# A change to a kernel

A Trainium2 kernel in Tile. Each change is traced through the code before it is run; then its result is given, and at the end why.

## The inputs

From the reference program:

~~~python
D_MODEL = 1024
BATCH = 1
SEQ = 256
DEPTH = 2
MEM_LEN = 256
SB_HEADS = 8
SB_HEAD_DIM = 64
SB_WIDTH = SB_HEADS * SB_HEAD_DIM
SB_BLOCK = 128
GDN_HEADS = 4
GDN_HEAD_DIM = 128
GDN_WIDTH = GDN_HEADS * GDN_HEAD_DIM
GDN_CHUNK = 64
CONV_WIDTH = 4
MIX_WIDTH = SB_WIDTH + GDN_WIDTH
OFF_SB = 3 * SB_WIDTH
OFF_GQKV = OFF_SB + 3 * GDN_WIDTH
OFF_GZ = OFF_GQKV + GDN_WIDTH
OFF_GA = OFF_GZ + GDN_HEADS
N_IN = OFF_GA + GDN_HEADS
XATTN_HEADS = 4
XATTN_HEAD_DIM = D_MODEL // XATTN_HEADS
D_FF = 2816
RMS_EPS = 1e-6
L2_EPS = 1e-6
F32 = jnp.float32
HEAD_DIM = 64
ROPE_DIM = HEAD_DIM // 4
ROPE_THETA = 500000.0
Q_BLOCK = 128
NEG_INF = -1e30
POS_BIG = 1e30
MOBA_HEADS = 6
MOBA_BLOCK = 256
MOBA_TOPK = 3
NSA_HEADS = 4
NSA_CMP_LEN = 32
NSA_CMP_STRIDE = 16
NSA_CMP_HIDDEN = 4 * HEAD_DIM
NSA_SLC_BLOCK = 64
NSA_SLC_TOPN = 16
NSA_WINDOW = 512
FOX_HEADS = 6
N_BRANCH = 3
MOBA_W = MOBA_HEADS * HEAD_DIM
NSA_W = NSA_HEADS * HEAD_DIM
FOX_W = FOX_HEADS * HEAD_DIM
def setup_inputs(seed=0):
    out = dict(first_inputs(seed))
    for name, value in second_inputs(seed + 1).items():
        if name != "x":
            out[name + "_2"] = value
    return out
def setup_inputs(seed=0):
    import zlib
    import numpy as np
    out = dict(_drawn_inputs(seed))
    spreads = {}
    factors = {'ffn1_norm': 4.082,
     'sb_out_norm': 3.547,
     'gdn_out_norm': 5.709,
     'xattn_norm': 8.0,
     'mem_norm': 8.0,
     'ffn2_norm': 6.21,
     'norm_g_2': 6.303,
     'b_gate_2': 8.0,
     'moba_qk_g_2': 8.0,
     'nsa_q_g_2': 8.0,
     'nsa_k_g_2': 8.0,
     'fox_qk_g_2': 8.0,
     'cmp_pe_2': 4.578}
    for name, (base, spread) in spreads.items():
        noise = np.random.default_rng([zlib.crc32(name.encode()), seed]).standard_normal(out[name].shape)
        drawn = base * np.exp(spread * noise) if base else spread * noise
        out[name] = jnp.asarray(drawn.astype(out[name].dtype))
    for name, factor in factors.items():
        out[name] = (out[name] * factor).astype(out[name].dtype)
    return out
~~~

## The kernel

This version passes the check below. Parts that the changes do not touch are left out, as marked.

~~~python
import heapq
from contextlib import ExitStack
import numpy as np
import concourse.bass as bass
import concourse.tile as tile
from concourse import mybir
from concourse._compat import with_exitstack
F32 = mybir.dt.float32
F32R = mybir.dt.float32r
BF = mybir.dt.bfloat16
AF = mybir.ActivationFunctionType
OP = mybir.AluOpType
AX = mybir.AxisListType
P = 128
# ... lines 15 to 20 left out
NCMP = 15
# ... lines 22 to 25 left out
LAY = "fv fq fk fz FA kv U mq h mk h mv h mz MA h nq CA h nz NA h g00 h g01 h g02 g10 g11"
# ... lines 27 to 32 left out
    at, out = 0, []
# ... lines 34 to 37 left out
(C_ID, C_G, C_EARLY, C_LTN, C_ONEN, C_BT, C_BO, C_H0, C_H1, C_TRI, C_ONE, C_I64, C_MS, C_NI, C_OFF, C_SBN, C_CAN, C_COS,
 C_SIN, C_CM, C_CN, C_CC, C_CS, C_CW, C_PE, C_AL, C_DT, C_BF, C_BG, C_I2, C_QG, C_W) = _columns(
    P, P, 0, P, P, P, P, P, P, P, P, 64, 64, 64, 6 * 64, P, P, 32, 32, 30, 30, 16, 16, 96, 64, 8, 8, 12, 48, 16, 14)
def shape_constants():
# ... lines 42 to 47 left out
    same = (p // 64) == (f // 64)
# ... lines 49 to 71 left out
    end = 16 * np.arange(NCMP) + 31
# ... lines 73 to 81 left out
    c[:2 * NCMP, C_I2:C_I2 + NCMP] = p[:2 * NCMP] % NCMP == np.arange(NCMP)[None, :]
    c[:NCMP, C_CC:C_CC + 16] = co
    c[:NCMP, C_CS:C_CS + 16] = si
# ... lines 85 to 151 left out
        self.at = at
# ... lines 153 to 269 left out
def kernel_body(ctx: ExitStack, tc: tile.TileContext, a, out):
# ... lines 271 to 274 left out
    V, A, G = Lazy(ck, "V", nc.vector, 0.15), Lazy(ck, "A", nc.scalar, 0.2), Lazy(ck, "G", nc.gpsimd, 0.2)
    const = ctx.enter_context(tc.tile_pool(name="const", bufs=1))
    res = ctx.enter_context(tc.tile_pool(name="res", bufs=1))
    wraw = ctx.enter_context(tc.tile_pool(name="wraw", bufs=3))
    wspl = ctx.enter_context(tc.tile_pool(name="wspl", bufs=4))
    xtp = ctx.enter_context(tc.tile_pool(name="xtp", bufs=2))
    b4 = ctx.enter_context(tc.tile_pool(name="b4", bufs=12))
    b2 = ctx.enter_context(tc.tile_pool(name="b2", bufs=12))
# ... lines 283 to 286 left out
    pso = ctx.enter_context(tc.tile_pool(name="pso", bufs=1, space=PS))
# ... lines 288 to 290 left out
    def k2(shape, nm, dt=F32):
        return b2.tile(shape, dt, tag="k2", name=nm)
    def small(nm, shape, bufs=2):
        return sm.tile(list(shape), F32, tag="s_" + nm, name=nm, bufs=bufs)
    slots = {"a": (psa, [0.0] * 4), "x": (psx, [0.0] * 2), "t": (pst, [0.0]), "o": (pso, [0.0])}
    def take(tag, shape, nm):
        pool, free = slots[tag]
        while not free:
            yield 0.2
        t = free.pop(free.index(min(free)))
        yield Wait(t)
        return pool.tile(shape, F32, tag=tag, name=nm)
# ... lines 303 to 321 left out
    def mm(o, lhsT, rhs, start=True, stop=True, skip=False):
        n = rhs.free_size()
        c = max(n, lhsT.free_size()) * (1 if lhsT.dtype in (F32R, BF) else 4) / 2400.0 + 0.002
        return Op(ck, "T", T.matmul, (), dict(out=o, lhsT=lhsT, rhs=rhs, start=start, stop=stop, skip_group_check=skip),
                  c, 0.2)
    def tr(o, i):
        m = i.shape[0]
        return Op(ck, "T", T.transpose, (o, i, ident[:m, :m]), {}, 0.11, 0.2)
    hT = res.tile([P, 8, S], F32, name="hT")
    cst = const.tile([P, C_W], F32, name="cst")
    load(cst[:, :C_EARLY], a["cst"][:, :C_EARLY])
# ... lines 333 to 337 left out
    def C(o, n=P):
        return cst[:, o:o + n]
# ... lines 340 to 356 left out
    def late_constants():
        load(cst[:, C_EARLY:], a["cst"][:, C_EARLY:])
# ... lines 359 to 402 left out
                t = self.raw_t[i] = wraw.tile([P, 4, 512], F32, tag="raw", name="raw")
# ... lines 404 to 421 left out
                hi = wspl.tile([P, 2, 512], F32R, tag="wh", name="wh")
# ... lines 423 to 428 left out
        def take(self, spec):
            w, k0, nk, n0, n = spec
            for b in blocks([spec]):
                for s0 in range(0, b[2], 2):
                    j = self.at
                    i, ss, sn, _ = self.subs[j]
                    assert self.raws[i][1:] == b[1:] and ss == s0
                    ck.wait(self.ready[j])
                    hi, lo = self.sub_t.pop(j)
                    self.at += 1
                    for c in range(sn):
                        yield b[1] - k0 + s0 + c, hi[:, c, :n], lo[:, c, :n]
                    self.free_at["sub", j] = ck.now + 0.2
                    ck.finish(self.used[j])
# ... lines 443 to 453 left out
        yield V.tensor_tensor(o_l, src, o_h.bitcast(F32), op=OP.subtract)
# ... lines 455 to 459 left out
    def gained_split(dst, c, t, src, gcols, n, bank):
        ts = slice(t * P, (t + 1) * P)
# ... lines 462 to 473 left out
    def mm3(o, xh, xl, wh, wl, first, last):
        for lhs, rhs, a0, a1 in ((xh, wh, first, False), (xh, wl, False, False), (xl, wh, False, last)):
            dense(mm(o, lhs, rhs, a0, a1))
    def lin(get_x, w, n0, n, done):
        spec = (w, 0, 8, n0, n)
        def body(wt):
            x = get_x()
            ps = [ps_a("pp") for t in range(2)]
            for c, wh, wl in wt.take(spec):
                xh, xl = x.part(c)
                for t in range(2):
                    ts = slice(t * P, (t + 1) * P)
# ... lines 486 to 488 left out
    def chunk_T(ps, n, wh, wl, xh, xl, first, last):
        for j in range(n // P):
            js = slice(j * P, (j + 1) * P)
            o = ps[j // 2][:, j % 2, :]
            for lhs, rhs, a0, a1 in ((wh, xh, first and j % 2 == 0, False), (wh, xl, False, False), (wl, xh, False, last)):
                dense(mm(o, lhs[:, js], rhs, a0, a1, skip=True))
# ... lines 495 to 506 left out
    def lin_halves(get_x, w, done, tokens=False):
        specs = [(w, 4 * kh, 4, n * 512, 512) for kh in range(2) for n in range(2)]
        def body(wt):
            x = get_x()
            ps = [[ps_a("pp") for t in range(2)] if tokens else banks_T(512) for n in range(2)]
            for kh in range(2):
                for n in range(2):
                    for c, wh, wl in wt.take(specs[2 * kh + n]):
                        c += 4 * kh
                        xh, xl = x.part(c)
                        if tokens:
                            for t in range(2):
                                ts = slice(t * P, (t + 1) * P)
# ... lines 520 to 539 left out
    def token_sums(accs):
        n = len(accs)
        ps = yield from take("x", [P, n, 2], "ssq")
        for i in range(n):
            for t in range(2):
                yield mm(ps[:, i, t:t + 1], accs[i][:, t * P:(t + 1) * P], one1)
# ... lines 546 to 552 left out
    def spread(r):
        ps = yield from take("x", [P, S], "rb")
        for t in range(2):
            yield mm(ps[:, t * P:(t + 1) * P], r[:, t:t + 1].to_broadcast([P, P]), ident)
# ... lines 557 to 629 left out
    def wide(rb):
        return rb[:, None, :].to_broadcast([P, 2, S])
    def to_h(scale, nxt, nx=None):
        def done(n, ps):
            def run():
                if nx is not None:
                    rb = yield from nx.scale_b()
                for i in range(2):
                    b = 2 * n + i
                    hs = hT[:, 2 * b:2 * b + 2, :]
                    if nx is None:
                        yield V.scalar_tensor_tensor(hs, ps[i], scale, hs, op0=OP.mult, op1=OP.add)
                        give("a")
                    else:
# ... lines 644 to 646 left out
                        yield V.tensor_tensor(hs, hs, d, op=OP.add)
# ... lines 648 to 650 left out
    def ffn(nx, w_in, w_out, nxt, between=None):
        act = Blocks()
        def block(n0, n):
# ... lines 654 to 664 left out
            def up(ps):
                mk = k4 if nk == 4 else k2
                blk = Xt(ck, mk([P, nk, S], "ah", F32R), mk([P, nk, S], "al", F32R))
                def run(i):
                    yield st["gate"]
                    sg = st["sg"][i]
                    cs = slice(2 * i, 2 * i + 2)
# ... lines 672 to 688 left out
    def mixer(nx, l, nxt, mem):
        w = a["w_in"][l]
        st = {}
# ... lines 692 to 715 left out
        halves = [slice(0, 64), slice(64, P)]
        def gz_done(half):
            def done(ps):
                def run():
# ... lines 720 to 726 left out
                    for t in range(2):
                        if half:
                            yield V.tensor_scalar(tmp[:, t, :], ps[t][:, 256:264], rs[:, t:t + 1], None, op0=OP.mult)
                        for hf, r in enumerate(halves):
                            for h, q in enumerate(halves):
                                yield A.activation(st["gz"][q, 2 * t + hf, half, :], ps[t][r, h * P:(h + 1) * P], AF.Silu,
                                                   scale=rs[r, t:t + 1])
                        give("a")
                    if half:
                        for hf, r in enumerate(halves):
                            for h, q in enumerate(halves):
                                yield V.tensor_copy(st["ab"][q, :, hf::2, :].rearrange("p a t j -> p t a j"),
# ... lines 739 to 775 left out
        def bu(v):
            return v[:, :, None].to_broadcast([P, 8, 64])
        def bc(o):
            return cst[:, None, o:o + 64].to_broadcast([P, 8, 64])
        def pair(x, u):
            return x[:, u % 2, u // 2].rearrange("p h q -> p (h q)")
        def gdn():
            ab = st["ab"]
            xg = small("xg", (P, 4, 2))
            yield V.tensor_tensor(xg, ab[:, 0], dtb[:, l, None, :].to_broadcast([P, 4, 2]), op=OP.add)
# ... lines 786 to 794 left out
            def ktrans():
                sq = k2([P, P], "ksq")
                for t in range(2):
                    us = slice(4 * t, 4 * t + 4)
                    pt = yield from take("x", [P, 4, P], "pt")
                    for u in range(4):
                        yield tr(pt[:, u, :], pair(ckk, 4 * t + u))
# ... lines 802 to 809 left out
            for u in range(8):
                yield mm(qs[:, u:u + 1], pair(sq, u), one1)
# ... lines 812 to 826 left out
            yield V.scalar_tensor_tensor(g, g, -1.0, ea[:, None, :].to_broadcast([P, 4, 2]), op0=OP.mult, op1=OP.mult)
            g8 = g.rearrange("p c j -> p (c j)")
            for i, cc in enumerate((C_BT, C_BO, C_H0, C_H1)):
                yield mm(qs[:, 8 + 8 * i:16 + 8 * i], C(cc), g8)
# ... lines 831 to 849 left out
            for u in range(8):
                for hf, r in enumerate(halves):
                    yield mm(gr[r, u, :], g8[r, u:u + 1].to_broadcast([64, 64]), cst[r, C_BT + 64 * hf:C_BT + 64 * hf + 64])
# ... lines 853 to 858 left out
            def bh(v, us):
                return v[:, us, None].to_broadcast([P, 4, P])
# ... lines 861 to 874 left out
            for i, (rhs, fac, dst) in enumerate(((ckk, rrb, B), (cq, rk, qk))):
                kp = yield from take("t", [P, 8, 64], "kp")
                for u in range(8):
                    for h, r in enumerate(halves):
                        x = (slice(None), u % 2, u // 2, h)
                        yield mm(kp[r, u, :], ckk[x], rhs[x])
# ... lines 881 to 890 left out
            def vtrans():
                for t in range(2):
                    us = slice(4 * t, 4 * t + 4)
                    pt = yield from take("x", [P, 4, P], "pt")
                    for u in range(4):
                        yield tr(pt[:, u, :], pair(cv, 4 * t + u))
# ... lines 897 to 900 left out
            for lev in range(1, 6):
                mp = yield from take("t", [P, 8, 64], "mp")
                for u in range(8):
                    for r in halves:
                        yield mm(mp[r, u, :], B[r, u, :], Dm[r, u, :])
# ... lines 906 to 909 left out
                for u in range(8):
                    for r in halves:
                        yield mm(ep[r, u, :], M[r, u, :], E[r, u, :])
# ... lines 913 to 923 left out
            for ci in range(4):
                t, hf = divmod(ci, 2)
                us = slice(2 * ci, 2 * ci + 2)
                if hf == 0:
                    o3 = k2([P, 4, P], "go")
                o = o3[:, 2 * hf:2 * hf + 2, :]
                def b2(v):
                    return v[:, us, None].to_broadcast([P, 2, P])
                pp = yield from take("x", [P, 2, 2, P], "p1")
                X = vs[:, us, :]
                if ci:
                    kS = yield from take("t", [P, 2, P], "kS")
                    X = k2([P, 2, P], "X")
                    for j, h in both:
                        yield mm(kS[halves[h], j, :], ckk[:, j, ci, h], St[:, 2 * j + h, :])
# ... lines 939 to 944 left out
                for j, h in both:
                    r = halves[h]
                    yield mm(vp[r, j, :], E[r, 2 * ci + j, :], X[r, j, :])
# ... lines 948 to 950 left out
                if ci:
                    for j, h in both:
                        yield mm(pp[halves[h], 1, j, :], cq[:, j, ci, h], St[:, 2 * j + h, :])
                if ci < 3:
# ... lines 955 to 957 left out
                    for j, h in both:
                        r = halves[h]
                        yield mm(sp[h][:, j, :], kend[r, 2 * ci + j, :], vn[r, j, :])
# ... lines 961 to 971 left out
                for j, h in both:
                    r = halves[h]
                    yield mm(pp[r, 0, j, :], qk[r, 2 * ci + j, :], vn[r, j, :])
# ... lines 975 to 980 left out
                if hf:
# ... lines 982 to 984 left out
        def gdn_out(t, o3):
# ... lines 986 to 996 left out
            yield V.tensor_tensor(o3, o3, ss[:, :, None].to_broadcast([P, 4, P]), op=OP.mult)
            pt = yield from take("t", [P, 4, P], "pt")
            for hd in range(4):
                yield tr(pt[:, hd, :], o3[:, hd, :])
            g = gain("gdn_out_norm", l, 1)
            parts = [(*(x[:, 4:8, t * P + 64 * hf:t * P + 64 * hf + 64] for x in (st["cat"].hi, st["cat"].lo)),
                      pt[:, 2 * hf:2 * hf + 2, :].rearrange("p j (h c) -> p (j h) c", h=2)) for hf in range(2)]
# ... lines 1004 to 1008 left out
        def sb():
# ... lines 1010 to 1013 left out
            def head(i):
                k, q = kT[i // 4][:, i % 4, :], qT[:, i // 2, :]
                z = yield from take("x", [P, 384], "z")
                yield mm(z[:, 0:256], k[:, 0:P], q, True, False, True)
                yield mm(z[:, 256:384], k[:, P:S], q[:, P:S], False, False, True)
                yield mm(z.rearrange("p (b t) -> p b t", t=P)[:, 0::2, :], idb, sbn[:, None, :].to_broadcast([P, 2, P]),
# ... lines 1020 to 1031 left out
            for i in range(9):
                if i < 8:
                    yield heads[i]
                    z, eh, el = es.pop(i)
                    for x in (eh, el):
                        yield mm(z[:, P:256], tri[:, 1], x[:, 256:384], False, False, True)
                        yield mm(z, tri[:, 0], x, False, x is el, True)
# ... lines 1039 to 1045 left out
                if i:
                    hd = i - 1
                    p = ps.pop(hd)
                    vc = slice(hd * 64, hd * 64 + 64)
# ... lines 1050 to 1052 left out
                    yield mm(po[:, 0, k, :], p[:, 0:P], sbv[:, 0, vc])
                    yield mm(po[:, 1, k, :], p[:, P:S], sbv[:, 0, vc], True, False)
                    yield mm(po[:, 1, k, :], p[:, S:384], sbv[:, 1, vc], False, True)
                    if k == 3:
# ... lines 1057 to 1063 left out
                        yield V.tensor_tensor(on.rearrange("p t (h d) -> p (t h) d", d=64), pf,
                                        ss[:, :, None].to_broadcast([P, 8, 64]), op=OP.mult)
# ... lines 1066 to 1069 left out
        def sb_out(on, c0):
            for t in range(2):
                pt = yield from take("x", [P, 2, P], "pt")
                for c in range(2):
                    yield tr(pt[:, c, :], on[:, t, c * P:(c + 1) * P])
                yield from gained_split(st["cat"], c0, t, pt, gain("sb_out_norm", l, 4)[:, c0:c0 + 2], 2, "x")
        at = {"c": 0, "g": 0, "s": 0, "m": 0}
# ... lines 1077 to 1092 left out
    def mem_prep(mem, l):
        def prep():
# ... lines 1095 to 1102 left out
            def run():
# ... lines 1104 to 1109 left out
                for t in range(2):
                    yield V.tensor_scalar(m[t], m[t], rs[:, t:t + 1], None, op0=OP.mult)
                    for n in range(2):
                        pt = yield from take("x", [P, 4, P], "pt")
                        for j in range(4):
                            yield tr(pt[:, j, :], m[t][:, (4 * n + j) * P:(4 * n + j + 1) * P])
# ... lines 1116 to 1147 left out
    def cross_attention(nx, l, nxt, mem):
        st = {"q": [None, None], "qf": [None, None], "hf": [None] * 4}
        def begin():
            st["o"] = xt_tiles("xo")
            st["qf"] = [ck.flag() for g in range(2)]
            st["hf"] = [ck.flag() for hd in range(4)]
            st["o"].ready = {c: st["hf"][c // 2] for c in range(8)}
# ... lines 1155 to 1167 left out
        def attend():
# ... lines 1169 to 1176 left out
            for i in range(len(units) + 1):
                if i < len(units):
# ... lines 1179 to 1182 left out
                    for d in range(2):
                        yield mm(s, qT[:, 2 * (hd % 2) + d, t * P:(t + 1) * P], memk[:, 2 * hd + d, :], d == 0, d == 1)
# ... lines 1185 to 1191 left out
                if i:
# ... lines 1193 to 1197 left out
                    for m in range(2):
                        yield tr(pt[:, m, :], p[:, m * P:(m + 1) * P])
# ... lines 1200 to 1206 left out
        def values(hd, pT):
# ... lines 1208 to 1210 left out
            for d in range(2):
                for m in range(2):
                    yield mm(po[:, d, :], memv[:, m, (2 * hd + d) * P:(2 * hd + d + 1) * P], pT[:, m, :], m == 0, m == 1)
            os = slice(2 * hd, 2 * hd + 2)
# ... lines 1215 to 1217 left out
            ck.finish(st["hf"][hd])
# ... lines 1219 to 1228 left out
    def layer2(nx, l, nxt):
        w = a["w_in_2"][l]
        st = {}
# ... lines 1232 to 1238 left out
        def setup():
            st["rsh_p"] = ck.spawn(halved())
            g16 = small("g16", (P, 5, 16), 1)
            st["kg"] = small("kg", (NCMP, 1, 64), 1)
# ... lines 1243 to 1246 left out
            load(st["kg"], bass.AP(tensor=src.tensor, offset=src.offset, ap=[[0, NCMP], [64, 1], [1, 64]]))
            def run():
                rt = st["rt"] = small("rt", (P, 2, 2, 5, 16), 1)
                for t in range(2):
                    co, si = cst[:, C_COS + 16 * t:C_COS + 16 * t + 16], cst[:, C_SIN + 16 * t:C_SIN + 16 * t + 16]
                    yield V.tensor_tensor(rt[:, t, 0], g16, co[:, None, :].to_broadcast([P, 5, 16]), op=OP.mult)
                    for d in (0, 8):
                        yield V.tensor_tensor(rt[:, t, 1, :, d:d + 8], g16[:, :, 8 - d:16 - d],
                                              si[:, None, d:d + 8].to_broadcast([P, 5, 8]), op=OP.mult)
            st["rt_p"] = ck.spawn(run(), 2)
        call(setup)
        def rotate(x, t, i, n=1):
# ... lines 1259 to 1261 left out
            yield from rope(x, co.to_broadcast(shape) if n == 1 else co, si.to_broadcast(shape) if n == 1 else si)
        def qgain(i, rows=P):
            return cst[:rows, C_QG + 7 * l + i:C_QG + 7 * l + i + 1]
# ... lines 1265 to 1267 left out
        def fv_done(ps):
            def run():
# ... lines 1270 to 1285 left out
                cp = yield from take("t", [P, 2, 6], "cum")
                yield mm(cp[:, 0, :], C(C_TRI), lf[:, 0, :])
                yield mm(cp[:, 1, :], C(C_ONE), lf[:, 0, :], True, False)
                yield mm(cp[:, 1, :], C(C_TRI), lf[:, 1, :], False, True)
                cs = st["cs"] = small("cs", (P, 2, 2, 6), 1)
                yield V.tensor_copy(cs[:, 0], cp)
                yield V.tensor_scalar(cs[:, 1], cp, -1.0, None, op0=OP.mult)
                give("t")
            st["cs_p"] = ck.spawn(run())
        def head_norm(ps, nh, eighth):
# ... lines 1296 to 1309 left out
            return q, [ss[:, t, :, None].to_broadcast([P, nh, 64]) for t in range(2)]
        def fox_done(i):
            def done(ps):
                def run():
# ... lines 1314 to 1317 left out
                    for t in range(2):
# ... lines 1319 to 1322 left out
                        for h0 in range(0, 6, 3):
                            pt = yield from take("t", [66, 3, P], "pt")
                            for j in range(3):
                                yield tr(pt[:, j, :], qa[:, h0 + j, :])
# ... lines 1327 to 1330 left out
        def qk_done(nm, nh, gi, eighth, put):
            def done(ps):
                def run():
                    q, f = yield from head_norm(ps, nh, eighth)
                    for t in range(2):
# ... lines 1336 to 1338 left out
                        for j in range(nh // 2):
                            yield tr(pt[:, j, :], q[t][:, 2 * j:2 * j + 2, :].rearrange("p h d -> p (h d)"))
# ... lines 1341 to 1344 left out
        halves = (slice(0, 64), slice(64, 128))
# ... lines 1346 to 1358 left out
        def put_stacked(t, pt, g):
            if t == 0:
                st["nq"] = k4([P, 4, S], "nq", F32R)
            ts = slice(t * P, (t + 1) * P)
            for i, h in enumerate(halves):
                yield A.activation(st["nq"][h, i::2, ts], pt[h], AF.Copy, scale=g[h])
            for i, h in enumerate(halves):
                yield V.scalar_tensor_tensor(st["nq"][halves[1 - i], i::2, ts], pt[h], g[h], st["nq"][h, i::2, ts].bitcast(F32),
                                             op0=OP.mult, op1=OP.subtract)
        def gate_done(nm, n):
            def done(ps):
                def run():
                    yield from scales()
                    o = st[nm] = (k2 if n == 256 else k4)([P, 2, n], nm)
                    ths = []
                    for t in range(2):
                        th = k2([P, n], "th")
                        ths.append(th)
                        yield A.activation(th, ps[t], AF.Tanh, scale=st["rsh"][:, t:t + 1])
                        yield A.activation(o[:, t, :], ps[t], AF.Copy, scale=st["rsh"][:, t:t + 1])
                        give("a")
                    for t in range(2):
                        yield V.scalar_tensor_tensor(o[:, t, :], ths[t], 1.0, o[:, t, :], op0=OP.add, op1=OP.mult)
                st[nm + "_p"] = ck.spawn(run())
            return done
        def kv_done(ps):
            def run():
                r = yield from scales()
                kv = [k2([P, 4, 2, 64], "kv") for t in range(2)]
                ngt = st["ng"] = small("ngt", (P, 2, 4, 3), 1)
                vcat = st["vcat"] = k2([P, 2, 2, 2, 64], "vcat", F32R)
                ks = k2([P, 2, 2, 64], "ks")
                sq = k2([P, 2, 2, 64], "kssq")
                ss = small("hss", (P, 2, 6))
                for t in range(2):
                    rt = r[:, t:t + 1]
                    yield V.tensor_scalar(ngt[:, t].rearrange("p h c -> p (h c)"), ps[t][:, 384:396],
                                          st["rsh"][:, t:t + 1], None, op0=OP.mult)
                    yield A.activation(kv[t][:, 0:2], ps[t][:, 0:128].rearrange("p (a d) -> p a d", a=2)[:, :, None, :]
                                       .to_broadcast([P, 2, 2, 64]), AF.Copy, scale=rt)
                    p4 = ps[t][:, 128:384].rearrange("p (a b d) -> p a b d", a=2, b=2)
                    yield from split_scaled(vcat[:, t, :, 0, :], vcat[:, t, :, 1, :], p4[:, :, 1, :], rt)
                    yield A.activation(ks[:, t], p4[:, :, 0, :], AF.Copy, scale=rt)
                    give("a")
                yield A.activation(ngt, ngt, AF.Tanh)
                yield A.activation(sq, ks, AF.Square)
                yield V.tensor_reduce(ss[:, :, 0:2], sq, axis=AX.X, op=OP.add)
                yield V.tensor_scalar(ss[:, :, 0:2], ss[:, :, 0:2], 1.0 / 64, EPS, op0=OP.mult, op1=OP.add)
                yield G.tensor_tensor(ss[:, :, 0:2], ss[:, :, 0:2], hpow[:, 0:4].rearrange("p (t h) -> p t h", t=2), op=OP.pow)
                yield V.tensor_scalar(ngt, ngt, 0.5, 0.5, op0=OP.mult, op1=OP.add)
                for i in range(2):
                    pt = yield from take("t", [P, 2, P], "pt")
                    for t in range(2):
                        yield tr(pt[:, t, :], kv[t][:, i].rearrange("p b d -> p (b d)"))
                    f = k2([P, 16, NCMP], "ft")
                    src = pt.rearrange("p t q -> p (t q)")
                    po = (l * 2 + i) * 16
                    for par in range(2):
                        q = slice(64 * par, 64 * par + 64)
                        yield V.tensor_tensor(f[q], _win(src[q], par, NCMP),
                                              pcol[q, po:po + 16, None].to_broadcast([64, 16, NCMP]), op=OP.add)
                    give("t")
                    fs = st["f", i] = k2([P, 16, 2, NCMP], "fs", F32R)
                    yield A.activation(fs[:, :, 0, :], f, AF.Copy)
                    yield V.tensor_tensor(fs[:, :, 1, :], f, fs[:, :, 0, :].bitcast(F32), op=OP.subtract)
                    ck.finish(st["f_p", i])
                kh, kl = st["kT"] = [k2([P, 2, S], "kvT", F32R) for i in range(2)]
                for t in range(2):
                    yield V.tensor_tensor(ks[:, t], ks[:, t], ss[:, t, 0:2, None].to_broadcast([P, 2, 64]), op=OP.mult)
                    yield from rotate(ks[:, t], t, 3, 2)
                    yield V.tensor_copy(kv[t][:, 2:4], ks[:, t, :, None, :].to_broadcast([P, 2, 2, 64]))
                for i in range(2):
                    pt = yield from take("t", [P, 2, P], "pt")
                    for t in range(2):
                        yield tr(pt[:, t, :], kv[t][:, 2 + i].rearrange("p b d -> p (b d)"))
                    yield from split_scaled(kh[:, i, :], kl[:, i, :], pt.rearrange("p t q -> p (t q)"), qgain(5 + i))
                    give("t")
            st["cmp_p"] = ck.flag()
            for i in range(2):
                st["f_p", i] = ck.flag()
                for part in range(HID):
                    st["hd_p", i, part] = ck.flag()
            st["kc_p"] = ck.spawn(compress())
            st["kv_p"] = ck.spawn(run())
        def hidden(i, part):
            n = 16 // HID
            spec = (a["cmp_w1_2"][l, i], n * part, n, 0, 256)
            def body(wt):
                ps = ps_a("hp")
                for c, wh, wl in wt.take(spec):
                    ck.wait(st["f_p", i])
                    x = st["f", i][:, n * part + c].rearrange("p a n -> p (a n)")
                    dense(mm(ps[:2 * NCMP, 0:256], x, wh, c == 0, False))
# ... lines 1452 to 1470 stand in the diff
            for i in range(2):
                t = small("w2t", (P, 2, 64))
                load(t, a["cmp_w2_2"][l, i].rearrange("(c p) d -> p c d", p=P))
                w2.append(t)
            for i in range(2):
# ... lines 1476 to 1490 stand in the diff
            ss = small("kcss", (NCMP, 1), 1)
            yield V.tensor_tensor(sq, k1, k1, op=OP.mult)
            yield V.tensor_reduce(ss, sq, axis=AX.X, op=OP.add)
            yield from inv_sqrt(ss, ss, 1, 64)
            yield V.tensor_scalar(k1, k1, ss, None, op0=OP.mult)
            yield V.tensor_tensor(k1, k1, st["kg"], op=OP.mult)
            yield from rope(k1, cst[:NCMP, None, C_CC:C_CC + 16], cst[:NCMP, None, C_CS:C_CS + 16])
            yield V.tensor_copy(kc[:, 1, :], kc[:, 0, :])
            pt = yield from take("t", [P, NCMP], "pt")
            yield tr(pt, kc.rearrange("n a d -> n (a d)"))
            yield A.activation(kcT[:, 0, 0:NCMP], pt, AF.Copy)
            yield V.tensor_tensor(kcT[:, 1, 0:NCMP], pt, kcT[:, 0, 0:NCMP].bitcast(F32), op=OP.subtract)
            give("t")
            ck.finish(st["cmp_p"])
        def cmp_attend():
            yield st["cmp_p"]
# ... lines 1507 to 1519 stand in the diff
                yield V.tensor_tensor(pcm, pcm, mx[:, :, None].to_broadcast([P, 4, NCMP]), op=OP.subtract)
                yield A.activation(pcm, pcm, AF.Exp)
                sums = small("nsum", (P, 4))
                yield V.tensor_reduce(sums, pcm, axis=AX.X, op=OP.add)
# ... lines 1524 to 1538 stand in the diff
        def causal(units, group, scores_of, v_of, finish):
            n = len(units)
            ps, pTs, ends, sums = {}, {}, [], {}
            scored, turned, used = ([ck.flag() for u in units] for k in range(3))
            def scores(i0):
                for i in range(i0, n, 2):
                    if i > AHEAD:
                        yield turned[i - AHEAD - 1]
                    t, ix = units[i]
                    w_, m = P * (t + 1), len(ix)
                    s = yield from take("x", [P, m, w_], "s")
                    for op in scores_of(s, t, ix):
                        yield op
                    yield mm(s[:, :, t * P:w_], idb, can[:, None, :].to_broadcast([P, m, P]), False, True, True)
                    mx = small("mx", (P, 4), 4)
                    yield V.tensor_reduce(mx[:, :m], s, axis=AX.X, op=OP.max, negate=True)
                    p = ps[i] = k2([P, m, w_], "p")
                    su = sums[i] = small("sums", (P, 4), 4)
                    for g in range(m):
                        yield A.activation(p[:, g, :], s[:, g, :], AF.Exp, bias=mx[:, g:g + 1], accum_out=su[:, g:g + 1])
                    give("x")
                    ck.finish(scored[i])
            def turns():
                for i in range(n):
                    if i > 1:
                        yield used[i - 2]
                    t, ix = units[i]
                    m = len(ix) * (t + 1)
                    yield scored[i]
                    pt = yield from take("t", [P, m, P], "pt")
                    p = ps.pop(i).rearrange("p g (j q) -> p (g j) q", q=P)
                    for j in range(m):
                        yield tr(pt[:, j, :], p[:, j, :])
                    del p
                    hi, lo = pTs[i] = [k2([P, m, P], "pT", F32R) for k in range(2)]
                    yield A.copy(hi, pt)
                    yield V.tensor_tensor(lo, pt, hi.bitcast(F32), op=OP.subtract)
                    give("t")
                    ck.finish(turned[i])
            for k in range(2):
                ck.spawn(scores(k), PR_ATT)
            ck.spawn(turns(), PR_ATT)
            for i in range(n):
                t, ix = units[i]
                yield turned[i]
                if i == 0 or group[i] != group[i - 1]:
                    po = yield from take("o", [P, 4, 2, 64], "po")
                    g0, heads, parts = 0, [], []
                hi, lo = pTs.pop(i)
                for g, x in enumerate(ix):
                    for j in range(t + 1):
                        v, k = v_of(x, j), g * (t + 1) + j
                        yield mm(po[:, g0 + g], hi[:, k, :], v, j == 0, False, True)
                        yield mm(po[:, g0 + g, 0, :], lo[:, k, :], v[:, 0, :], False, j == t, True)
                del hi, lo
                parts.append((sums.pop(i), g0, len(ix)))
                heads += ix
                g0 += len(ix)
                if i == n - 1 or group[i + 1] != group[i]:
                    ends.append(ck.spawn(finish(t, heads, po, parts), PR_ATT))
                ck.finish(used[i])
            for p in ends:
                yield p
        def numerators(po, n):
            u = k2([P, n, 64], "ut")
            yield V.tensor_reduce(u, po[:, :n].rearrange("p g c d -> p g d c"), axis=AX.X, op=OP.add)
            give("o")
            return u
        def heads6(q_of, k_of, v_of, z):
            def scores_of(s, t, ix):
                for g, hd in enumerate(ix):
                    yield mm(s[:, g, :], q_of(hd)[:, t * P:(t + 1) * P], k_of(hd)[:, 0:P * (t + 1)], g == 0, False, True)
            def finish(t, heads, po, parts):
                n = len(heads)
                zt = z[:, t, :].rearrange("p (h d) -> p h d", d=64)
                for s, g0, m in parts:
                    yield V.reciprocal(s[:, :m], s[:, :m])
                    zp = zt[:, heads[g0]:heads[g0] + m, :]
                    yield V.tensor_tensor(zp, zp, s[:, :m, None].to_broadcast([P, m, 64]), op=OP.mult)
                u = yield from numerators(po, n)
# ... lines 1619 to 1622 left out
        def to_u(src, c0, n):
            def part(t):
                pt = yield from take("x", [P, n, P], "pt")
                for j in range(n):
                    yield tr(pt[:, j, :], src[:, t, j * P:(j + 1) * P])
# ... lines 1628 to 1647 left out
        def attend_nsa():
# ... lines 1649 to 1652 left out
            nq, vcat, nz, uc = st["nq"], st["vcat"], st["nz"], st["u_nsa"]
            def scores_of(s, t, ix):
                w_ = P * (t + 1)
                for g in range(0, len(ix), 2):
                    for i in range(2):
                        yield mm(s[:, g:g + 2, :], nq[:, ix[g][0], t * P:(t + 1) * P], st["kT"][i][:, :, 0:w_],
                                 g == 0 and i == 0, False, True)
            def finish(t, heads, po, parts):
                h0 = heads[0][0]
                hs = slice(h0, h0 + 2)
# ... lines 1663 to 1668 left out
                for s, g0, m in parts:
                    yield V.tensor_tensor(u[:, g0:g0 + m], u[:, g0:g0 + m], s[:, :m, None].to_broadcast([P, m, 64]), op=OP.mult)
                f = u.rearrange("p (h c) d -> p h c d", c=2)
                yield V.tensor_tensor(f[:, :, 0], f[:, :, 0], f[:, :, 1], op=OP.add)
                yield V.tensor_tensor(f[:, :, 0], f[:, :, 0], uc[:, t, :].rearrange("p (h d) -> p h d", d=64)[:, hs], op=OP.add)
                zp = nz[:, t, :].rearrange("p (h d) -> p h d", d=64)[:, hs]
                yield V.tensor_tensor(zp, f[:, :, 0], zp, op=OP.mult)
            both = lambda *hs: [(hd, br) for hd in hs for br in range(2)]
# ... lines 1677 to 1714 left out
        def up_done(n, i, b):
            def done(ps):
# ... lines 1717 to 1719 left out
                def run(k):
# ... lines 1721 to 1723 left out
                    cs = slice(2 * k, 2 * k + 2)
# ... lines 1725 to 1731 left out
                    if i == 2:
                        x, xs = st["mx"], slice(4 * n + 2 * k, 4 * n + 2 * k + 2)
# ... lines 1734 to 1746 left out
        steps = {
# ... lines 1748 to 1759 left out
            "nq": lambda: lin(nx, w, 1536, 256, qk_done("nq", 4, 2, True, put_stacked)),
# ... lines 1761 to 1783 left out
        def tokens():
            st["ho"] = [k4([P, D], "ho") for t in range(2)]
            for t in range(2):
                for n in range(2):
                    pt = yield from take("x", [P, 4, P], "pt")
                    for j in range(4):
                        yield tr(pt[:, j, :], hT[:, 4 * n + j, t * P:(t + 1) * P])
# ... lines 1791 to 1808 left out
    def first():
        def run(b):
            pt = yield from take("x", [P, 2, S], "pt")
            for i in range(2):
                for t in range(2):
                    yield tr(pt[:, i, t * P:(t + 1) * P], h0[t][:, (2 * b + i) * P:(2 * b + i + 1) * P])
# ... lines 1815 to 1842 left out
def kernel(**inputs):
# ... lines 1844 to 1847 left out
    for name in _INS + ["cst"]:
        v = packed(inputs) if name == "cst" else np.ascontiguousarray(inputs[name])
# ... lines 1850 to 1856 left out
~~~

## The check

Each version is built for the chip and then run in the instruction-level simulator with its race detector on. The run must end, and the outputs must be finite and agree with the reference within bounds. A version can fail by a data race, a semaphore race, a deadlock, NaN or inf, wrong values, a read of memory that it has not written, or a refusal by the build. The simulator fills memory that was never written with NaN and refuses most reads of bytes that still belong to an earlier tile. Tile gives a tile its slot at its first write; tiles of one tag take their slots in the order in which the code first writes them, while other ready work may be reordered; a deadlock over slots is found when the kernel is built.

## Change 1, to the kernel above

~~~diff
--- before.py
+++ after.py
@@ -1452,19 +1452,21 @@
                     dense(mm(ps[:2 * NCMP, 0:256], x, wl, False, c == n - 1))
                 def run():
                     if part == 0:
-                        hs = st["hd", i] = k2([2 * NCMP, 256], "hs")
-                        yield V.tensor_copy(hs, ps[:2 * NCMP, 0:256])
+                        hs = st["hd", i] = k2([P, 256], "hs")
+                        nc.gpsimd.memset(hs, 0.0)
+                        yield V.tensor_copy(hs[:2 * NCMP], ps[:2 * NCMP, 0:256])
                     else:
                         yield st["hd_p", i, part - 1]
                         hs = st["hd", i]
-                        yield V.tensor_tensor(hs, hs, ps[:2 * NCMP, 0:256], op=OP.add)
+                        yield V.tensor_tensor(hs[:2 * NCMP], hs[:2 * NCMP], ps[:2 * NCMP, 0:256], op=OP.add)
                     give("a")
                     ck.finish(st["hd_p", i, part])
                 ck.spawn(run())
             step([spec], body)
         def compress():
             kc = small("kc", (NCMP, 2, 64), 1)
-            vc = st["vc"] = small("vc", (NCMP, 64), 1)
+            vc = st["vc"] = small("vc", (P, 4, 64), 1)
+            nc.gpsimd.memset(vc, 0.0)
             kcT = st["kcT"] = sm.tile([P, 2, 16], F32R, tag="s_kcT", name="kcT", bufs=1)
             nc.gpsimd.memset(kcT.bitcast(F32), 0.0)
             w2 = []
@@ -1476,15 +1478,26 @@
                 yield st["hd_p", i, HID - 1]
                 hp = yield from take("t", [P, 2, 16], "hT")
                 for hf in range(2):
-                    yield mm(hp[:, hf, 0:NCMP], st["hd", i][:, hf * P:(hf + 1) * P], cst[:2 * NCMP, C_I2:C_I2 + NCMP])
+                    yield mm(hp[:, hf, 0:NCMP], st["hd", i][:, hf * P:(hf + 1) * P], cst[:, C_I2:C_I2 + NCMP])
                 th = small("cth", (P, 2, 16))
                 yield A.activation(th[:, :, 0:NCMP], hp[:, :, 0:NCMP], AF.Tanh, scale=0.5)
                 yield V.scalar_tensor_tensor(th[:, :, 0:NCMP], th[:, :, 0:NCMP], 1.0, hp[:, :, 0:NCMP], op0=OP.add, op1=OP.mult)
                 give("t")
-                cp = yield from take("t", [NCMP, 64], "cp")
-                for hf in range(2):
-                    yield mm(cp, th[:, hf, 0:NCMP], w2[i][:, hf, :], hf == 0, hf == 1)
-                yield V.tensor_scalar(kc[:, 0, :] if i == 0 else vc, cp, 0.5, None, op0=OP.mult)
+                if i == 0:
+                    cp = yield from take("t", [NCMP, 64], "cp")
+                    for hf in range(2):
+                        yield mm(cp, th[:, hf, 0:NCMP], w2[i][:, hf, :], hf == 0, hf == 1)
+                    yield V.tensor_scalar(kc[:, 0, :], cp, 0.5, None, op0=OP.mult)
+                else:
+                    th4 = k2([P, 2, 4, 32], "cth4")
+                    nc.gpsimd.memset(th4, 0.0)
+                    yield V.tensor_copy(th4[:, :, :, 0:NCMP], th[:, :, None, 0:NCMP].to_broadcast([P, 2, 4, NCMP]))
+                    cp = yield from take("t", [P, 64], "cp")
+                    for hf in range(2):
+                        yield mm(cp, th4[:, hf].rearrange("p h n -> p (h n)"), w2[i][:, hf, :], hf == 0, hf == 1)
+                    for hd in range(4):
+                        r = slice(32 * hd, 32 * hd + 32)
+                        yield V.tensor_scalar(vc[r, hd, :], cp[r], 0.5, None, op0=OP.mult)
                 give("t")
             k1 = kc[:, 0:1, :]
             sq = small("kcsq", (NCMP, 1, 64), 1)
@@ -1507,13 +1520,16 @@
             yield st["nq_p"]
             nq, u = st["nq"], st["u_nsa"]
             for t in range(2):
-                pcm = small("pcm", (P, 4, NCMP))
-                s = yield from take("t", [P, 4, 16], "sc")
+                pad = small("pcm", (P, 4, 32))
+                nc.gpsimd.memset(pad, 0.0)
+                pcm = pad[:, :, 0:NCMP]
+                s = yield from take("t", [P, 4, 2, 16], "sc")
                 for hd in range(4):
-                    for i in range(2):
-                        yield mm(s[:, hd, :], nq[:, hd, t * P:(t + 1) * P], st["kcT"][:, i, :], i == 0, i == 1)
-                yield V.tensor_tensor(pcm, s[:, :, 0:NCMP],
+                    yield mm(s[:, hd].rearrange("p i n -> p (i n)"), nq[:, hd, t * P:(t + 1) * P],
+                             st["kcT"].rearrange("p i n -> p (i n)"))
+                yield V.tensor_tensor(pcm, s[:, :, 0, 0:NCMP],
                                       cst[:, None, C_CN + 15 * t:C_CN + 15 * t + 15].to_broadcast([P, 4, NCMP]), op=OP.add)
+                yield V.tensor_tensor(pcm, s[:, :, 1, 0:NCMP], pcm, op=OP.add)
                 give("t")
                 mx = small("mx4", (P, 4))
                 yield V.tensor_reduce(mx, pcm, axis=AX.X, op=OP.max)
@@ -1524,15 +1540,13 @@
                 yield V.tensor_tensor(pcm, pcm, cst[:, None, C_CM + 15 * t:C_CM + 15 * t + 15].to_broadcast([P, 4, NCMP]), op=OP.mult)
                 yield V.reciprocal(sums, sums)
                 yield V.tensor_tensor(sums, sums, st["ng"][:, t, :, 0], op=OP.mult)
-                pt = yield from take("t", [NCMP, 4, P], "pt")
-                for hd in range(4):
-                    yield tr(pt[:, hd, :], pcm[:, hd, :])
-                pcT = k2([NCMP, 4, P], "pcT")
+                pt = yield from take("t", [P, P], "pt")
+                yield tr(pt, pad.rearrange("p h n -> p (h n)"))
+                pcT = k2([P, P], "pcT")
                 yield A.copy(pcT, pt)
                 give("t")
                 pc = yield from take("t", [P, 4, 64], "pc")
-                for hd in range(4):
-                    yield mm(pc[:, hd, :], pcT[:, hd, :], st["vc"])
+                yield mm(pc.rearrange("p h d -> p (h d)"), pcT, st["vc"].rearrange("p h d -> p (h d)"))
                 yield V.tensor_tensor(u[:, t, :].rearrange("p (h d) -> p h d", d=64), pc,
                                 sums[:, :, None].to_broadcast([P, 4, 64]), op=OP.mult)
                 give("t")
~~~

### Trace

1. The diff, hunk by hunk.
   - Hidden step: `hs` (tag k2) grows from 30 to 128 partitions by 256. A GpSimd memset is added, and writes narrow to `hs[:2 * NCMP]`.
   - `vc` (tag s_vc, one buffer) grows from (15, 64) to (P, 4, 64), with a memset.
   - The `hp` matmul contracts 128 rows of `hs` and `cst` instead of 30.
   - For i == 1, a new k2 tile `th4` [P, 2, 4, 32], a wider `cp` [P, 64], and four quadrant writes into `vc`.
   - `cmp_attend`: `pad` (tag s_pcm) is (P, 4, 32) with a memset, and `s` is [P, 4, 2, 16] with one matmul per head and a second add.
   - One transpose of `pad`, `pcT` [P, P], and one matmul against flattened `vc`.

2. `hs`. Part 0 executes `nc.gpsimd.memset(hs, 0.0)` and then `V.tensor_copy(hs[:2 * NCMP], ...)`. The memset is the first write of the tile and covers [128, 256]. The copy overwrites rows 0 to 29. Two engines touch the same bytes, and Tile tracks that write-after-write on the tile. Parts 1 and later wait on `st["hd_p", i, part - 1]` and add to rows 0 to 29 only, one operand in PSUM and one in SBUF, both starting at partition 0. Rows 30 to 127 stay zero, and the memset is in SBUF, which GpSimd can reach.

3. The `hp` matmul. `lhsT` is `st["hd", i][:, hf * P:(hf + 1) * P]`: K = 128, M = 128. `rhs` is `cst[:, C_I2:C_I2 + NCMP]`: K = 128, N = 15. Could rows 30 to 127 of those `cst` columns be unwritten or NaN? They come by `load(cst[:, C_EARLY:], a["cst"][:, C_EARLY:])`, which covers all partitions. The printed host line fills only rows below 30, and the array's creation is in omitted lines. Any finite value there meets a zero of `hs`, so the sum over rows 0 to 29 is unchanged. A NaN would need a host array that is not initialised, and nothing printed shows one.

4. `vc`. The memset runs at the start of `compress()`, before its first wait. In the second layer it needs the single s_vc slot, whose last reader is the first layer's `mm(pc..., st["vc"]...)`. That reader feeds `u`, hence the first layer's output, and needs nothing from the second layer. The neighbouring `kcT` memset waits in the same way on readers of the first layer. No cycle follows.

5. The i == 1 branch. `th4` is zeroed, and then `V.tensor_copy(th4[:, :, :, 0:NCMP], th[:, :, None, 0:NCMP].to_broadcast([P, 2, 4, NCMP]))` writes columns 0 to 14 of each 32. The source reads only columns 0 to 14 of `th`, all written by the activation and the scalar_tensor_tensor; column 15 of `th` is never read. `th4[:, hf]` flattens to 128 stationary columns, column 32h + n. The output `cp` has partition 32h + n: hf = 0 starts, hf = 1 stops, N = 64. Rows with n at 15 or above come out zero, written by the matmul itself.

6. Block writes. For hd = 0, 1 and 3, `r` is 0:32, 32:64 and 96:128. `vc[r, hd, :]` and `cp[r]` start at the same partition, a quadrant boundary, and the output is SBUF fp32. After this `vc[32h + n, h, :]` holds half of `cp`, and the other heads' columns stay zero from the memset. `give("t")` follows the branch, once per taken `cp`; the i == 0 branch takes one and gives one as well. The bank count balances.

7. Does `th4` exhaust the 12 k2 slots? It is 256 floats, 1 KiB per partition, no larger than the existing `kv` tile at 512 floats, so the slot size does not grow. It is held from its memset until the second `cp` matmul, which needs the "t" bank. A holder of "t" in `turns()` needs two k2 slots for `hi` and `lo` before it gives the bank back. If long-lived tiles filled the rest, that would be a cycle. Known long-lived ones are `vcat`, two `kT` tiles, and the `hs` for i = 1; with `th4` five are held, leaving seven. `turns()` waits on `used[i - 2]`, so older pT pairs already have their readers issued, and those matmuls do not need "t". The scores run at most `AHEAD` units ahead, and `AHEAD` and most of the `steps` table are in omitted lines. The printed lines do not produce the cycle; a small risk stays.

8. `pad` and `s`. `pad` gets a full memset before `pcm = pad[:, :, 0:NCMP]` is written. `s` takes 4 * 32 fp32 = 512 bytes, within one bank. Each `s[:, hd]` receives one matmul with start and stop true, N = 32, with F32R on both operands. Four starts share a bank: does a later `first_mm` damage an earlier head? The Trainium skill's PSUM page says it clears bits and not data, over the bank, and nothing accumulates afterwards here. The finished columns survive.

9. Values of the scores. Previously kcT hi and lo accumulated into 16 columns; now they land in `s[:, hd, 0]` and `s[:, hd, 1]`. The two adds form s0 + mask, then s1 + that. Each VectorE add has one PSUM input, as the PSUM page requires. `give("t")` follows both adds. kcT column 15 is zero from its memset and is not read from `s`. Rounding differs only in fp32 order; where the mask is a large negative, s1 is absorbed either way and the later mask multiply removes it.

10. The transpose. `pad` flattens to [128, 128], and columns 15 to 31 of each head are zero because every later in-place operation uses the view `pcm`. `tr(pt, ...)` takes `ident[:128, :128]` and fills all of `pt`. `A.copy(pcT, pt)` fills all of `pcT`, so no unwritten byte reaches the matmul.

11. The product. `pc` flattens to [128, 256], 1 KiB in one bank. `lhsT` is `pcT` with K = (h, n) and M = queries; `rhs` is `vc` flattened to [128, 256]. The sum over 32h' + n of pcm times `vc[32h' + n, h]` keeps only h' = h. This equals the four former products. Does `vc` arrive in time? `cmp_attend` begins with `yield st["cmp_p"]`, finished at the end of `compress()`, after the vc writes.

12. Space. `vc` grows from 256 to 1024 bytes and `pcm` from 240 to 512 bytes over two buffers, about 1.3 KiB per partition. The total cannot be formed from the printed lines.

13. Weighing. Indexing, masks and engine rules close. The riskiest new access is the single matmul over the block-diagonal `vc`, closed by its memset and the four `vc[r, hd, :]` writes. What remains is the extra k2 tile against 12 slots, possible but not shown. The forecast is a pass.

Verdict before the run: it passes the check (chance of passing: 85 in 100).

### Result

The version passed the check. It also gave the right result on a Trainium2 chip.

## Why change 1 passed

A near version deadlocked:

~~~text
DeadlockException: Deadlock detected!
Tile raw_16388 (needed by I-16389, InstDMACopy from kernel.py::316) is waiting for a slot of tag 'raw' (without tag= or offset=, a tile's tag is its name) of pool 'wraw' (bufs=3); all of that tag's slots are held by raw_16201, raw_16270, raw_16312.
Tile ut_16348 (needed by I-16350, InstTensorReduce from kernel.py::149) is waiting for a slot of tag 'k2' of pool 'b2' (bufs=12); all of that tag's slots are held by cth4_15328, fs_15587, hs_16169, kvT_15611, kvT_15612, nz_16318, pT_16288, pT_16289, qh_16144, qh_16145, th_16326, vcat_15339.
[cut]
~~~

From that version to this one:

~~~diff
--- before.py
+++ after.py
@@ -1468,6 +1468,4 @@
             vc = st["vc"] = small("vc", (P, 4, 64), 1)
             nc.gpsimd.memset(vc, 0.0)
-            th4 = k2([P, 2, 4, 32], "cth4")
-            nc.gpsimd.memset(th4, 0.0)
             kcT = st["kcT"] = sm.tile([P, 2, 16], F32R, tag="s_kcT", name="kcT", bufs=1)
             nc.gpsimd.memset(kcT.bitcast(F32), 0.0)
@@ -1492,4 +1490,6 @@
                     yield V.tensor_scalar(kc[:, 0, :], cp, 0.5, None, op0=OP.mult)
                 else:
+                    th4 = k2([P, 2, 4, 32], "cth4")
+                    nc.gpsimd.memset(th4, 0.0)
                     yield V.tensor_copy(th4[:, :, :, 0:NCMP], th[:, :, None, 0:NCMP].to_broadcast([P, 2, 4, NCMP]))
                     cp = yield from take("t", [P, 64], "cp")
~~~

The easiest place to break was how long the new k2 tile `th4` holds one of twelve slots. In the passing version `th4 = k2([P, 2, 4, 32], "cth4")` and its memset stand in the `else` branch. That branch runs for i == 1 only, after `yield st["hd_p", i, HID - 1]`, the `hp` matmuls and `th`. So in code order the slot is taken after the value hidden sums, and it is free after the two `cp` matmuls.

In the near version the same two lines stood at the head of `compress()`, beside the `vc` memset. The memset is the first write and takes the slot there, long before any hidden sum. The message shows `cth4_15328` among the twelve k2 holders, beside `fs_15587` and `hs_16169`, which belong to the hidden steps that `compress()` waits for, while `ut_16348` waits for a slot and `raw_16388`, a weight load, waits for a raw slot. Likely the blocked weight stream keeps the remaining hidden work from running, so `th4` is never read and released; the message is cut before the full cycle.

The rule comes from the code and the message: a slot is held from first write to last use. Values hold because each head has its own 32 columns of `th4` and `pad`, zero past the first 15, and because its columns of `vc` are zero outside its own 32 rows.

The trace in hindsight. The forecast was right. Step 7 decided it: it names the k2 count and says `th4` is held from its memset to the second `cp` matmul. It did not say that placing the memset after the `hd_p` wait is what shortens the hold, and it rested partly on omitted lines (`AHEAD`, most of the `steps` table). Its list of long-lived tiles, "`vcat`, two `kT` tiles, and the `hs` for i = 1", leaves out `nz`, which `attend_nsa` still has to read (the near run shows `nz_16318` holding a slot), and counts `hs`, whose last readers are the `hp` matmuls, which the code issues before `th4` in this version; with `nz` in place of `hs`, five are held and "leaving seven" stands. `fs` is rightly absent from it: its last readers are the hidden matmuls, which the code issues before `th4` in this version. Step 12: the sums hold: `vc` 256 to 1024 bytes, `pcm` 240 to 512 over two buffers, 1312 bytes in all. Step 3's doubt over unwritten `cst` rows is settled by the result, as is step 7's small risk.

To carry over. When a change adds a tile to a shared-tag pool inside a coroutine that waits on other work, check whether its first write comes before or after those waits, and count every tile held across them, including ones kept in a dictionary.
